# A change to a kernel

A Trainium2 kernel in raw Bass. Each change is traced through the code before it is run; then its result is given, and at the end why.

## The inputs

From the reference program:

~~~python
D_MODEL = 1024
BATCH = 1
SEQ = 512
DEPTH = 1
N_MIXERS = 4
N_SSD_LAYERS = (DEPTH + N_MIXERS - 1) // N_MIXERS
N_GLA_LAYERS = (DEPTH + N_MIXERS - 2) // N_MIXERS
N_RWKV_LAYERS = (DEPTH + N_MIXERS - 3) // N_MIXERS
N_S5_LAYERS = (DEPTH + N_MIXERS - 4) // N_MIXERS
DEEPNORM_ALPHA = (2 * DEPTH) ** 0.25
DEEPNORM_BETA = (8 * DEPTH) ** -0.25
LN_EPS = 1e-5
RMS_EPS = 1e-5
SSD_D_INNER = 2 * D_MODEL
SSD_HEAD_DIM = 64
SSD_N_HEADS = SSD_D_INNER // SSD_HEAD_DIM
SSD_N_GROUPS = 4
SSD_D_STATE = 128
SSD_CONV = 4
SSD_CHUNK = 64
SSD_CONV_DIM = SSD_D_INNER + 2 * SSD_N_GROUPS * SSD_D_STATE
SSD_IN_DIM = SSD_D_INNER + SSD_CONV_DIM + SSD_N_HEADS
GLA_N_HEADS = 4
GLA_D_K = D_MODEL // 2
GLA_D_V = D_MODEL
GLA_GATE_RANK = 16
GLA_TAU = 16.0
GLA_CHUNK = 64
GLA_IN_DIM = 2 * GLA_D_K + 2 * GLA_D_V + GLA_GATE_RANK
RWKV_HEAD_DIM = 64
RWKV_N_HEADS = D_MODEL // RWKV_HEAD_DIM
RWKV_DECAY_LORA = 64
RWKV_A_LORA = 64
RWKV_GATE_LORA = 160
RWKV_GN_EPS = 64e-5
TOP_K = 2
~~~

The reference program's inputs, by name, type and shape:

~~~text
x: float32 [1, 512, 1024]
c: float32 [1, 1024]
ada_w: float32 [1, 1024, 6144]
ada_b: float32 [1, 6144]
ln1_g: float32 [1, 1024]
ln1_b: float32 [1, 1024]
ln2_g: float32 [1, 1024]
ln2_b: float32 [1, 1024]
ssd_w_in: float32 [1, 1024, 5152]
ssd_conv_w: float32 [1, 4, 3072]
ssd_conv_b: float32 [1, 3072]
ssd_dt_bias: float32 [1, 32]
ssd_a_log: float32 [1, 32]
ssd_d: float32 [1, 32]
ssd_norm_g: float32 [1, 2048]
ssd_w_out: float32 [1, 2048, 1024]
gla_w_in: float32 [0, 1024, 3088]
gla_w_gate: float32 [0, 16, 512]
gla_b_gate: float32 [0, 512]
gla_norm_g: float32 [0, 1024]
gla_w_out: float32 [0, 1024, 1024]
rwkv_mu: float32 [0, 6, 1024]
rwkv_w_in: float32 [0, 3, 1024, 1024]
rwkv_w0: float32 [0, 1024]
rwkv_w_w1: float32 [0, 1024, 64]
rwkv_w_w2: float32 [0, 64, 1024]
rwkv_a0: float32 [0, 1024]
rwkv_w_a1: float32 [0, 1024, 64]
rwkv_w_a2: float32 [0, 64, 1024]
rwkv_w_g1: float32 [0, 1024, 160]
rwkv_w_g2: float32 [0, 160, 1024]
rwkv_k_k: float32 [0, 1024]
rwkv_k_a: float32 [0, 1024]
rwkv_r_k: float32 [0, 16, 64]
rwkv_gn_g: float32 [0, 1024]
rwkv_gn_b: float32 [0, 1024]
rwkv_w_out: float32 [0, 1024, 1024]
s5_w_in: float32 [0, 1024, 1024]
s5_a_re: float32 [0, 64, 64]
s5_a_im: float32 [0, 64, 64]
s5_log_dt: float32 [0, 64]
s5_b_re: float32 [0, 64, 64, 16]
s5_b_im: float32 [0, 64, 64, 16]
s5_c_re: float32 [0, 64, 16, 64]
s5_c_im: float32 [0, 64, 16, 64]
s5_d: float32 [0, 1024]
s5_w_glu: float32 [0, 1024, 2048]
s5_w_out: float32 [0, 1024, 1024]
moe_w_up: float32 [1, 16, 1024, 2048]
moe_w_down: float32 [1, 16, 1024, 1024]
router_w: float32 [1024, 16]
router_b: float32 [16]
~~~

## The kernel

This version passes the check below. Parts that the changes do not touch are left out, as marked.

~~~python
from contextlib import ExitStack
import numpy as np
import concourse.bass as bass
from concourse import mybir
F32 = mybir.dt.float32
F32R = mybir.dt.float32r
I32 = mybir.dt.int32
ALU = mybir.AluOpType
ACT = mybir.ActivationFunctionType
AX = mybir.AxisListType
ds = bass.ds
P = 128
D = 1024
T = 512
DC = D // P
TT = T // P
G = 4
HG = 8
HD = 64
NS = 128
DI = 2048
GW = DI // G
NTAP = 4
XBC = 2
NT = XBC + GW // P
# ... lines 26 to 33 left out
CONSTS = 16
# ... lines 35 to 37 left out
ROWS = 2 * T
BLOCKS = ROUNDS * E
def build(nc, x, c, ada_w, ada_b, ln1_g, ln1_b, ln2_g, ln2_b, w_in, conv_w, conv_b, dt_bias, a_log,
          d_skip, norm_g, w_out, w_up, w_down, router_w, router_b, out):
    ctx = ExitStack()
    with ctx:
        def space(stack, name, words, dtype):
            whole = stack.enter_context(nc.sbuf_tensor(name, [P, words], dtype))
            top = [0]
            def place(n, at=None):
                if at is None:
                    at = top[0]
                    top[0] += n
                assert at + n <= words, (name, at + n)
                return whole[:, at:at + n]
            place.top = top
# ... lines 54 to 60 stand in the diff
        before = place(P)
        iota = place(P)
        taps = place(120).rearrange("p (k j) -> p k j", k=5)
# ... lines 64 to 69 stand in the diff
        ccol = place(DC)
        cact = place(DC)
        onep = place(4)
        gmask = place(4)
        every8 = place(HG)
# ... lines 75 to 77 left out
        aneg = place(1)
        tok = place(TT * 96).rearrange("p (c s h) -> p c s h", c=TT, s=3)
        elast = place(HG * G * TT).rearrange("p (j n) -> p j n", j=HG)
        oacc = place(TT * D).rearrange("p (t n) -> p t n", t=TT)
# ... lines 82 to 88 left out
        both = place
        nblk_i = ctx.enter_context(nc.sbuf_tensor("nblk_i", [1, 2], I32))
        h2d = nc.dram_tensor("h2d", (T, D), F32).ap()
        ydram = nc.dram_tensor("ydram", (ROWS, D), F32).ap()
        half = ExitStack()
        place = space(half, "early", 8 * D, F32)
# ... lines 95 to 98 left out
        place = space(half, "raw", 2 * DC * D, F32)
# ... lines 100 to 102 left out
        place = space(half, "ssd_r", 2 * DC * T + 4 * D + 2 * 4 * T + G * T + HG, F32R)
        hin = place(2 * DC * T).rearrange("p (s k t) -> p s k t", s=2, k=DC)
        wsplit = place(4 * D).rearrange("p (u s n) -> p u s n", u=2, s=2)
        ysplit = place(2 * 4 * T).rearrange("p (s k t) -> p s k t", s=2, k=4)
        acg = place(G * T).rearrange("p (g t) -> p g t", g=G)
        every8r = place(HG)
        place = space(half, "ssd", 23724, F32)
# ... lines 110 to 115 left out
        yT = place(4 * T).rearrange("p (k t) -> p k t", k=4)
# ... lines 117 to 119 left out
        adaA = [a for k in range(4) for a in (place(2 * D, adaA_at + k * 2 * D), early[:, k, :])]
# ... lines 121 to 134 left out
        gtaps = place(5 * NT).rearrange("p (k j) -> p k j", k=5)
        gnd = place(8).rearrange("p (s j) -> p s j", s=2)
# ... lines 137 to 151 left out
        squares = [ebc[:, 0, :], ebc[:, 1, :]] + [mh[:, i].rearrange("p c t -> p (c t)") for i in range(2)]
        accA = place(2 * D, state_at)
        wdt = place(DC * 32, m_at).rearrange("p (k n) -> p k n", k=DC)
        dtsplit = [ysplit[:, part, 0, 0:DC * 32].rearrange("p (k n) -> p k n", k=DC) for part in range(2)]
        rows = place(2 * P, m_at + 256).rearrange("p (s n) -> p s n", s=2)
        dtv = [place(T, m_at + 512 * (i + 1)) for i in range(5)]
        stk = place(T, m_at + 512 * 6)
        half.close()
        half = ExitStack()
        place = space(half, "moe", 21000, F32)
# ... lines 162 to 169 left out
        place.top[0] = ring_at + 14 * D
# ... lines 171 to 196 left out
        place = space(half, "moe_r", 21200, F32R)
# ... lines 198 to 204 left out
        place = space(half, "moe_i", 2 * (BLOCKS + 2) + 2, I32)
# ... lines 206 to 209 left out
        ps = ctx.enter_context(nc.psum_tensor("ps", [P, 8, 512], F32))
        bank = lambda i: ps[:, i, :]
# ... lines 212 to 219 stand in the diff
        s_uh, s_ul, s_unit = sems("s_uh s_ul s_unit")
        s_cv0, s_tap, s_cv, s_silu, s_gtap, s_zc, s_zs = sems("s_cv0 s_tap s_cv s_silu s_gtap s_zc s_zs")
        s_cb, s_cbm, s_btr, s_btok, s_xtr, s_xdt, s_xw, s_gc = sems("s_cb s_cbm s_btr s_btok s_xtr s_xdt s_xw s_gc")
        s_st, s_stu, s_stm = sems("s_st s_stu s_stm")
        s_abc, s_seg, s_dec, s_e, s_m, s_ch = sems("s_abc s_seg s_dec s_e s_m s_ch")
        s_y, s_y1, s_yz, s_sq, s_sqs, s_ms = sems("s_y s_y1 s_yz s_sq s_sqs s_ms")
        s_var, s_sqrt, s_rs, s_yh, s_yl = sems("s_var s_sqrt s_rs s_yh s_yl")
        s_out, s_oacc, s_adau, s_bc, s_bcu = sems("s_out s_oacc s_adau s_bc s_bcu")
        s_adap, s_modt, s_rwp, s_rws, s_rwc, s_wo, s_prex, s_xfa, s_xfd, s_diag = sems("s_adap s_modt s_rwp s_rws s_rwc s_wo s_prex s_xfa s_xfd s_diag")
        s_n, s_fold, s_var1, s_sd1, s_shift, s_nrm, s_sum, s_lasth, s_lastl, s_row, s_done = sems("s_n s_fold s_var1 s_sd1 s_shift s_nrm s_sum s_lasth s_lastl s_row s_done")
        ld_zero, s_first, s_h2f, s_x1p, s_pool = sems("ld_zero s_first s_h2f s_x1p s_pool")
        s_h2t, s_h2tc, s_lg, s_mx, s_ex, s_mask, s_pos, s_nblk = sems("s_h2t s_h2tc s_lg s_mx s_ex s_mask s_pos s_nblk")
        s_wh, s_wl, s_wu = sems("s_wh s_wl s_wu")
        s_tab, s_tabc, s_sel, s_idxp, s_idx, s_gix, s_six, s_ready = sems("s_tab s_tabc s_sel s_idxp s_idx s_gix s_six s_ready")
        s_gate0, ld_h2, ld_g, ld_sc = sems("s_gate0 ld_h2 ld_g ld_sc")
        s_xgt, s_xeh, s_xel, s_gate, s_hid, s_hp, s_hTh, s_hTl, s_ye = sems("s_xgt s_xeh s_xel s_gate s_hid s_hp s_hTh s_hTl s_ye")
# ... lines 236 to 242 left out
        mod_bank = lambda p: (0, 7)[p % 2]
# ... lines 244 to 252 left out
        def groups(run, body, last):
            with run.Fori(0, G - 1) as g:
                body(g)
            last(G - 1)
        ZU, XU, OU = ZT, NT, 4
# ... lines 258 to 269 left out
            return 16 * (MU // RING) * b + 16 * (i // RING)
        @block.sync
# ... lines 272 to 288 stand in the diff
                    sp.wait_ge(s_ul, u - 1)
                sp.dma_start(stage[:, slot, :].rearrange("p (k n) -> p k n", k=DC), w_v[:, :, ds(col, P)]).then_inc(ld_u[slot], 16)
            def load_x(g, i):
                load_tile(unit_x(g, i), i % 2, g * NS + (COL_B, COL_C)[i] if i < XBC else g * GW + (COL_X + (i - XBC) * P))
            for i in range(NT):
                load_x(0, i)
            wo_v = w_out.rearrange("l (g k p) n -> p (l g) k n", p=P, k=4)
            def ada_piece(g, k):
                sp.wait_ge(s_adau, DC * g + max(k, 1))
                sp.dma_start(ada[:, k % 2, :], adaA_v[:, k, ds(g * D + 2 * D, D)]).then_inc(ld_ada[k % 2], 16)
            def load_bias(g):
                sp.dma_start(modr[:, ds(g, 1), :].rearrange("p a n -> p (a n)"),
                             ada_b[0:1, ds(g * D + 2 * D, D)].broadcast_to([P, D])).then_inc(ld_bg, 16)
            def mod_piece(k):
                if k == 2:
                    sp.wait_ge(s_silu, NT * G)
                elif k == 3:
                    sp.wait_ge(s_y, 4 * G)
                elif k == 4:
                    sp.wait_ge(s_ms, G)
                sp.dma_start(pieces[k], adaA_v[:, k, ds((G - 1) * D + 2 * D, D)]).then_inc(ld_adaA[k], 16)
# ... lines 310 to 446 left out
        def _(pool):
# ... lines 448 to 455 left out
            sel_of(causal, ALU.is_ge, 0, [[1, P]], -1).then_inc(s_const, 1)
            sel_of(before, ALU.is_ge, -1, [[1, P]], -1).then_inc(s_const, 1)
            sel_of(ident, ALU.is_equal, 0, [[1, P]], -1).then_inc(s_const, 1)
            sel_of(gmask, ALU.is_ge, 0, [[-HG, G]], 1).then_inc(s_const, 1)
            sel_of(earlier, ALU.is_ge, -1, [[1, 4], [-1, 4]], 0).then_inc(s_const, 1)
            sel_of(later, ALU.is_ge, -1, [[-1, 4], [1, 4]], 0).then_inc(s_const, 1)
            pool.wait_ge(s_const, 10)
            pool.affine_select(out=gmask, in_=gmask, compare_op=ALU.is_ge, fill=0.0, base=HG - 1,
                               pattern=[[HG, G]], channel_multiplier=-1).then_inc(s_const, 1)
            pool.memset(halves[0:2, :], 1.0).then_inc(s_const, 1)
            pool.wait_ge(s_const, 14)
            pool.affine_select(out=halves[0:2, :], in_=halves[0:2, :], compare_op=ALU.is_ge, fill=0.0, base=0,
                               pattern=[[1, P]], channel_multiplier=-HD).then_inc(s_const, 1)
            pool.wait_ge(s_const, 15)
            pool.affine_select(out=halves[0:2, :], in_=halves[0:2, :], compare_op=ALU.is_ge, fill=0.0, base=HD - 1,
                               pattern=[[-1, P]], channel_multiplier=HD).then_inc(s_const, 1)
            def unit_low(u, slot, to=None):
                to = wsplit[:, slot] if to is None else to
                pool.wait_ge(s_uh, u + 1)
                pool.tensor_tensor(to[:, 1, :], stage[:, slot, :], to[:, 0, :].bitcast(F32), ALU.subtract).then_inc(s_ul, 1)
            pool.wait_ge(s_dth, 1)
            pool.tensor_tensor(dtsplit[1], wdt, dtsplit[0].bitcast(F32), ALU.subtract).then_inc(s_dtl, 1)
            for k in range(0, DC, 2):
                pool.wait_ge(s_hinh, k + 1)
                pool.tensor_tensor(hin[:, 1, k, :], hraw[:, k % 4, :], hin[:, 0, k, :].bitcast(F32), ALU.subtract).then_inc(s_hinl, 1)
                if k == 4:
                    unit_low(0, 0)
            unit_low(1, 1)
            for i in range(2, XU):
# ... lines 485 to 493 stand in the diff
                    pool.wait_ge(s_y, 4 * g + (h - 4) // 2 + 1)
                pool.tensor_tensor(ch[:, h % 4, :], cT[:, P:], ebc[:, h % 2, P:], ALU.mult).then_inc(s_ch, 1)
            def turn(g, last):
                heads_after = {1: (0, 1), 2: (2,), 3: (3,), 4: (4, 5), 5: (6, 7)}
                for i in range(TU - (XU if last else 0)):
# ... lines 499 to 501 left out
                    if i == (5 if last else 7):
                        for q in (1, 2, 3):
                            pool.wait_ge(s_sq, 4 * g + q + 1)
                            if q > 1:
                                pool.wait_ge(s_sqs, 3 * g + q - 1)
                            pool.tensor_tensor(squares[0], squares[0], squares[q], ALU.add).then_inc(s_sqs, 1)
# ... lines 508 to 513 left out
            def gather(n):
                pool.wait_ge(s_idx, n + 1)
                pool.wait_ge(s_xgt, 2 * n)
                pool.tensor_copy(gix, idx[:, ds(n, 1), 0]).then_inc(s_gix, 1)
# ... lines 518 to 583 left out
        def _(act):
            act.sem_inc(s_e, 1)
            act.dma_start(rows[0:96, 0, :], conv_w.rearrange("a k (j p) -> (a k j) p", p=P)).then_inc(ld_small, 16)
            act.dma_start(rows[96:120, 0, :], conv_b.rearrange("a (j p) -> (a j) p", p=P)).then_inc(ld_small, 16)
# ... lines 588 to 593 stand in the diff
            act.dma_start(wdt, w_in.rearrange("l (k p) n -> p (l k) n", p=P)[:, :, COL_DT:COL_DT + 32]).then_inc(ld_wdt, 16)
            act.wait_ge(ld_c, 16)
            act.activation(cact, ccol, ACT.Silu).then_inc(s_cact, 1)
            def unit_high(u, slot, nth):
                act.wait_ge(ld_u[slot], 16 * nth)
                if not (isinstance(u, int) and u < 2):
                    act.wait_ge(s_unit, u - 1)
# ... lines 601 to 607 stand in the diff
                act.activation(hin[:, 0, k, :], hraw[:, k % 4, :], ACT.Identity).then_inc(s_hinh, 1)
                if k == 4:
# ... lines 610 to 612 left out
            act.activation(dtv[0][0:32], ps[0:32, 3, :], ACT.Identity, bias=dtb[0:32]).then_inc(s_prea, 1)
            act.wait_ge(s_pre, 1)
            act.activation(dtv[1][0:32], dtv[1][0:32], ACT.Exp, scale=-1.0).then_inc(s_prea, 1)
            act.wait_ge(s_pre, 2)
            act.activation(dtv[4][0:32], dtv[2][0:32], ACT.Ln).then_inc(s_prea, 1)
            def turn_unit(g, i):
                unit_high(TU * g + (XU + i), i % 2, TU // 2 * g + (XU // 2 + i // 2 + 1))
            def conv0(g, i):
                act.wait_ge(s_unit, unit_x(g, i) + 1)
                if i == 0:
                    act.wait_ge(s_gtap, 3 * g + 3)
                if i >= 2 or not (isinstance(g, int) and g == 0):
                    act.wait_ge(s_silu, NT * g + i - 1)
                act.activation(conv[:, i % 2, :], bank(i % 2), ACT.Identity, bias=gtaps[:, 4, i:i + 1],
                               scale=gtaps[:, 3, i:i + 1]).then_inc(s_cv0, 1)
            def silu(g, i):
                act.wait_ge(s_cv, NT * g + i + 1)
                to = bT if i == 0 else cT if i == 1 else xT[:, i - XBC, :]
                act.activation(to, conv[:, i % 2, :], ACT.Silu).then_inc(s_silu, 1)
            def zcopy(g, i):
                act.wait_ge(s_unit, unit_z(g, i) + 1)
                act.activation(yT[:, i, :], bank(i % 2), ACT.Identity).then_inc(s_zc, 1)
            def exps(g, h):
                act.wait_ge(s_seg, HG * g + h + 1)
                act.activation(seg[:, h % 2], seg[:, h % 2], ACT.Exp).then_inc(s_dec, 1)
                if h >= 2:
                    act.wait_ge(s_ch, HG * g + h - 1)
                act.activation(ebc[:, h % 2, :], bank(2 + h % 2), ACT.Exp).then_inc(s_e, 1)
            def square(g, q):
                act.wait_ge(s_yz, 4 * g + q + 1)
# ... lines 643 to 648 stand in the diff
                act.activation(btok, bank4(5), ACT.Identity).then_inc(s_btok, 1)
                act.wait_ge(s_yl, 4 * g + 1)
# ... lines 651 to 667 left out
                for j in range(2):
                    act.activation(yT[:, 2 * j:2 * j + 2, :], yT[:, 2 * j:2 * j + 2, :], ACT.Silu).then_inc(s_zs, 1)
# ... lines 670 to 674 left out
                if not last:
                    silu(g + 1, 0)
# ... lines 677 to 686 stand in the diff
                act.wait_ge(s_var, g + 2)
                act.activation(rstd4, rstd4, ACT.Sqrt).then_inc(s_sqrt, 1)
# ... lines 689 to 691 left out
                if last:
                    act.wait_ge(s_abc, HG * G)
                    for i in (6, 7):
                        act.wait_ge(ld_u[i % 2], 16 * (TU // 2 * g + (XU // 2 + i // 2 + 1)))
                        act.activation(wlate[i - 6][:, 0, :], stage[:, i % 2, :], ACT.Identity).then_inc(s_uh, 1)
                else:
# ... lines 698 to 701 left out
                    silu(g + 1, 4)
                    silu(g + 1, 5)
# ... lines 704 to 718 stand in the diff
            conv0(0, 4)
            turn_unit(0, 0)
# ... lines 721 to 725 left out
            act.activation(elast, elast, ACT.Exp).then_inc(s_el, 1)
            groups(act, lambda g: turn(g, False), lambda g: turn(g, True))
            def half_rows(h):
# ... lines 729 to 731 left out
                act.activation(preT[h % 4], bank4(turn_bank(h)), ACT.Identity).then_inc(s_h2tc, 1)
# ... lines 733 to 735 left out
            def fold_diagonals():
                act.wait_ge(s_rwp, 1)
                act.wait_ge(s_yz, 4 * G)
                act.wait_ge(s_y, 4 * G)
# ... lines 740 to 826 left out
            act.activation(lnr, lnr, ACT.Identity, scale=ALPHA).then_inc(s_fold, 1)
# ... lines 828 to 837 left out
            act.activation(rows2[:, 0, :], yblk, ACT.Identity).then_inc(s_lasth, 1)
            for t in range(TT):
                act.wait_ge(s_var1, TT + t + 1)
                act.activation(rstd[:, t:t + 1], mv[:, t, 1:2], ACT.Sqrt, bias=epsc).then_inc(s_sd1, 1)
                if t < TT - 1:
                    act.wait_ge(s_shift, TT + t + 1)
                    act.activation(first[t], first[t], ACT.Identity, scale=rstd[:, t:t + 1]).then_inc(s_nrm, 1)
        @block.vector
# ... lines 846 to 868 stand in the diff
                half = column_half(accA, n)
                dve.scalar_tensor_tensor(half, column_half(adaA[DC - 1], n), cact[:, DC - 1:DC], half, ALU.mult, ALU.add).then_inc(s_adaA, 1)
            modcol = lambda k, a: modc[:, 4 * (k // 2) + 2 * a + k % 2:4 * (k // 2) + 2 * a + k % 2 + 1]
            def hin_low(k):
                dve.wait_ge(s_hinh, k + 1)
                dve.tensor_tensor(hin[:, 1, k, :], hraw[:, k % 4, :], hin[:, 0, k, :].bitcast(F32), ALU.subtract).then_inc(s_hinv, 1)
            for k in range(DC):
# ... lines 876 to 883 stand in the diff
                dve.tensor_scalar(hraw[:, k % 4, :], bank(x_bank(k)), modcol(k, 1), modcol(k, 0),
                                  ALU.mult, ALU.add).then_inc(s_hraw, 1)
# ... lines 886 to 896 stand in the diff
                    s = NTAP - 1 - k
                    if n:
                        dve.wait_ge(s_tap, 2 * (NT * g + i) + n)
                    op = dve.scalar_tensor_tensor(conv[:, i % 2, s:], ps[:, i % 2, 0:T - s], gtaps[:, k, i:i + 1],
                                                  conv[:, i % 2, s:], ALU.mult, ALU.add)
                    op.then_inc(s_cv if n == 2 else s_tap, 1)
            def seg_head(g, h):
                dve.wait_ge(s_abc, HG * g + h + 1)
                if h >= 2:
                    dve.wait_ge(s_m, HG * g + h - 1)
                for k in range(TT):
                    a = gtok[:, k, 0, h:h + 1]
                    op = dve.tensor_scalar(seg[:, h % 2, k, :], ps[:, 2 + h % 2, k * P:(k + 1) * P], a, a, ALU.min, ALU.subtract)
                op.then_inc(s_seg, 1)
            def mix_head(g, h):
                dve.wait_ge(s_dec, HG * g + h + 1)
                if h == 0:
                    dve.wait_ge(s_cbm, g + 1)
# ... lines 915 to 917 left out
            def ada_piece(g, k):
                dve.wait_ge(ld_ada[k % 2], 16 * (4 * g + k // 2 + 1 + k % 2))
                if k == 0:
                    dve.tensor_scalar(acc, ada[:, 0, :], cact[:, 0:1], None, ALU.mult).then_inc(s_adau, 1)
# ... lines 922 to 959 left out
            def residual(n, t):
# ... lines 961 to 965 left out
                dve.wait_ge(s_oacc, 8 * (G - 1) + i + 2)
# ... lines 967 to 972 left out
            def skip(g, q):
# ... lines 974 to 977 left out
                dve.scalar_tensor_tensor(yt, xT[:, q, :], gnd[:, 1, q:q + 1], bank(6 + q % 2), ALU.mult, ALU.add).then_inc(s_y1, 1)
            def gate(g, q):
                yt = seg[:, q % 2].rearrange("p c t -> p (c t)")
# ... lines 981 to 986 stand in the diff
                dve.tensor_copy(gnd[:, 1, :], dskip[:, ds(4 * g, 4)]).then_inc(s_gc, 1)
                dve.wait_ge(s_gc, 4 * g + 3)
                dve.wait_ge(s_cb, g + 1)
                dve.tensor_tensor(cbm, bank4(4), causal.unsqueeze(1).broadcast_to([P, TT, P]), ALU.mult).then_inc(s_cbm, 1)
                for k in range(TT):
                    dve.wait_ge(s_xtr, TT * g + k + 1)
                    src = bank(x_banks[k]).rearrange("p (h n) -> p h n", h=HG)
                    col = lambda n: gtok[:, k, n, :].unsqueeze(2).broadcast_to([P, HG, HD])
                    dve.tensor_tensor(xdt[:, k, :].rearrange("p (h n) -> p h n", h=HG), src, col(1), ALU.mult).then_inc(s_xdt, 1)
                    if k < 3:
                        dve.tensor_tensor(xw[:, k, :].rearrange("p (h n) -> p h n", h=HG), src, col(2), ALU.mult).then_inc(s_xw, 1)
                dve.wait_ge(s_el, 1)
                dve.tensor_copy(gel, elast[:, :, ds(TT * g, TT)]).then_inc(s_gc, 1)
                dve.wait_ge(s_gc, 4 * g + 4)
                for h in range(HG):
# ... lines 1002 to 1006 left out
                if not last:
                    xbc_taps(g + 1)
                dve.wait_ge(s_m, HG * g + HG - 1)
                skip(g, 0)
                mix_head(g, HG - 1)
                dve.wait_ge(s_m, HG * g + HG)
# ... lines 1013 to 1015 left out
                if not last:
                    xbc_tile(g + 1, 0)
                    xbc_tile(g + 1, 1)
                skip(g, 2)
                gate(g, 2)
# ... lines 1021 to 1028 stand in the diff
                dve.wait_ge(s_ms, g + 1)
                dve.tensor_scalar(rstd4, ps[:, 4, 0:TT], 1.0 / GW, EPS, ALU.mult, ALU.add).then_inc(s_var, 1)
                if not last:
                    xbc_tile(g + 1, 3)
# ... lines 1033 to 1035 left out
                dve.reciprocal(rstd4, rstd4).then_inc(s_rs, 1)
                if not last:
                    xbc_tile(g + 1, 4)
                    ada_piece(g, 2)
                    ada_piece(g, 3)
                    xbc_tile(g + 1, 5)
# ... lines 1042 to 1044 left out
                if last:
                    router_weights()
                    dve.wait_ge(ld_x, 32 * TT)
# ... lines 1048 to 1052 left out
                for n in range(0 if last else 2):
                    for t in range(TT):
# ... lines 1055 to 1058 left out
                        if n == 0 and t == 0:
                            dve.wait_ge(ld_zero, 32)
                        o = oacc[:, t, n * 512:(n + 1) * 512]
                        dve.scalar_tensor_tensor(o, bank(out_bank(t)), rstd4[:, t:t + 1], o, ALU.mult, ALU.add).then_inc(s_oacc, 1)
                        if n and t in (1, 2):
                            gate_row(g, t - 1, t - 1)
# ... lines 1065 to 1073 stand in the diff
                pre[0] += 1
                op.then_inc(s_pre, 1)
                dve.wait_ge(s_pre, pre[0])
            step(dve.scalar_tensor_tensor(ev, v, -1.0, v, ALU.mult, ALU.max))
            dve.wait_ge(s_prea, 3)
# ... lines 1079 to 1091 stand in the diff
            dve.tensor_copy(stk[32:64], v)
            for k in range(TT):
                op = dve.tensor_tensor_scan(stk[0:32, k * P:(k + 1) * P], ones[0:32, :],
                                            cv[:, k * P:(k + 1) * P], 0.0, ALU.mult, ALU.add)
# ... lines 1096 to 1115 stand in the diff
            dve.tensor_copy(elast, ps[:, 4, 0:P].rearrange("p (j n) -> p j n", j=HG)).then_inc(s_tok, 1)
            xbc_tile(0, 5)
            dve.wait_ge(s_tok, 2)
            groups(dve, lambda g: turn(g, False), lambda g: turn(g, True))
            def scale(t):
                dve.wait_ge(s_sd1, t + 1)
                link(dve.reciprocal(rstd[:, t:t + 1], rstd[:, t:t + 1]))
# ... lines 1123 to 1128 left out
            def low(b, i):
                dve.wait_ge(s_wh, moe_unit(b, i) + 1)
                dve.tensor_tensor(wr[:, part_slot(i), 1, :], ring[i % RING], wr[:, part_slot(i), 0, :].bitcast(F32), ALU.subtract).then_inc(s_wl, 1)
# ... lines 1132 to 1307 left out
            def finish(t):
# ... lines 1309 to 1312 left out
                dve.reciprocal(rstd[:, t:t + 1], rstd[:, t:t + 1]).then_inc(s_shift, 1)
# ... lines 1314 to 1318 left out
            dve.wait_ge(ld_ln, 16 * 4)
# ... lines 1320 to 1325 left out
        def _(pe):
            mm = nc.tensor.matmul
            pe.wait_ge(s_const, CONSTS)
            def x_chunk(k):
# ... lines 1330 to 1356 stand in the diff
                return wsplit[:, slot, 0, :].rearrange("p (k n) -> p k n", k=k), wsplit[:, slot, 1, :].rearrange("p (k n) -> p k n", k=k)
            def tile(u, slot, to):
                pe.wait_ge(s_ul, u + 1)
                wh, wl = parts(slot, DC, P)
                for k in range(DC):
                    mm(to, wh[:, k, :], hin[:, 0, k, :], start=(k == 0), stop=False)
                    mm(to, wh[:, k, :], hin[:, 1, k, :], start=False, stop=False)
                    op = mm(to, wl[:, k, :], hin[:, 0, k, :], start=False, stop=(k == DC - 1))
                op.then_inc(s_unit, 1)
            def xbc_tile(g, i):
                if i >= 2:
                    pe.wait_ge(s_cv, NT * g + i - 1)
                elif not isinstance(g, int):
                    pe.wait_ge(s_zc, ZT * (g - 1) + i + 3)
                tile(unit_x(g, i), i % 2, bank(i % 2))
# ... lines 1372 to 1381 left out
            for k in range(DC):
                pe.wait_ge(s_hinv if k % 2 else s_hinl, k // 2 + 1)
                mm(ps[0:32, 3, :], dtsplit[0][:, k, :], hin[:, 0, k, :], start=(k == 0), stop=False)
# ... lines 1385 to 1401 stand in the diff
                mm(bank(2 + h % 2), every8r[:, h:h + 1].broadcast_to([P, P]),
                   acg[:, ds(g, 1), :].rearrange("p a t -> p (a t)"), start=True, stop=True).then_inc(s_abc, 1)
            def state_sum(g, k):
# ... lines 1405 to 1409 left out
                mm(bank(5), btok[:, k, :], xw[:, k, :], start=True, stop=True).then_inc(s_st, 1)
            def y_pair(g, q):
                pe.wait_ge(s_m, HG * g + 2 * q + 2)
                pe.wait_ge(s_ch, HG * g + 2 * q + 2)
# ... lines 1414 to 1426 left out
            def mod_piece(k):
                pe.wait_ge(ld_adaA[k], 16 * 2)
                for n in range(2):
                    op = mm(bank(2 + n), cact[:, k:k + 1].broadcast_to([P, P]), pieces[k][:, n * 512:(n + 1) * 512], start=(k == 0), stop=(k == DC - 1))
                    if k == DC - 1:
                        op.then_inc(s_bc, 1)
                if k < DC - 1:
                    op.then_inc(s_adap, 1)
            def project(n, t):
                i = n * TT + t
                if i == 0:
                    pe.wait_ge(s_zc, ZT * G)
                elif i == 2:
                    pe.wait_ge(s_var, G + 1)
                elif i >= 3:
                    pe.wait_ge(s_oacc, 8 * (G - 1) + 1 + i - 2)
                for kk in range(2):
                    if t == 0:
                        pe.wait_ge(s_ul, unit_o(G - 1, 2 * n + kk, True) + 1)
# ... lines 1446 to 1451 stand in the diff
                        mm(bank(wo_bank(i)), yh, wl, start=False, stop=False)
                        op = mm(bank(wo_bank(i)), yl, wh, start=False, stop=(k == 3))
                op.then_inc(s_wo, 1)
            def half_turned(h):
# ... lines 1456 to 1459 left out
                for k in range(4):
                    op = nc.tensor.transpose(ps[:, turn_bank(h), k * P:(k + 1) * P], xt[:, t, n * 512 + k * P:n * 512 + (k + 1) * P], ident)
                op.then_inc(s_h2t, 1)
            def half_logits(h):
# ... lines 1464 to 1467 left out
                for k in range(4):
                    op = mm(ps[:, 5, t * E:(t + 1) * E], preT[h % 4][:, k, :], rwc[:, 4 * n + k, :], start=(h == 0 and k == 0), stop=(h == 2 * TT - 1 and k == 3))
                op.then_inc(s_lg, 1)
            def fold_row(i):
                if i == 3:
                    pe.wait_ge(s_fold, 1)
                else:
                    pe.wait_ge(s_oacc, 8 * (G - 1) + 1 + (7, 6, 8)[i])
                pe.wait_ge(s_diag, i // 2 + 1)
                n = i % 2
                mm(bank(fold_bank[i]), ones, diag[i // 2][:, 4 * n:4 * n + 4, :].rearrange("p k n -> p (k n)"), start=True, stop=True).then_inc(s_rws, 1)
            def last_projection():
                pe.wait_ge(s_bcu, 2 * (G - 1) + 1)
                for a in range(2):
                    for k in range(DC):
                        r = (a * DC + k) * 32
# ... lines 1484 to 1493 stand in the diff
                project(0, 2)
                half_turned(0)
                project(0, 3)
                half_turned(1)
                project(1, 0)
                half_logits(0)
                half_turned(2)
                project(1, 1)
                half_logits(1)
                half_turned(3)
                project(1, 2)
                half_logits(2)
                half_turned(4)
                project(1, 3)
                half_logits(3)
                half_turned(5)
                half_logits(4)
                half_turned(6)
                half_logits(5)
                fold_row(0)
                fold_row(1)
                half_turned(7)
                half_logits(6)
                half_logits(7)
                fold_row(2)
                fold_row(3)
# ... lines 1520 to 1524 left out
            def turn(g, last):
# ... lines 1526 to 1562 left out
                if not last:
                    xbc_tile(g + 1, 0)
                    xbc_tile(g + 1, 1)
                if last:
                    last_projection()
# ... lines 1568 to 1588 stand in the diff
                    if q == 0:
                        pe.wait_ge(s_e, HG * g + HG + 1)
                    wh, wl = parts(q % 2, 2, 512)
                    for t in range(TT):
# ... lines 1593 to 1595 left out
                        for k2 in range(2):
                            k = 2 * kk + k2
                            mm(bank(out_bank(t)), ysplit[:, 0, k, tt], wh[:, k2, :], start=(k == 0), stop=False)
                            mm(bank(out_bank(t)), ysplit[:, 0, k, tt], wl[:, k2, :], start=False, stop=False)
                            op = mm(bank(out_bank(t)), ysplit[:, 1, k, tt], wh[:, k2, :], start=False, stop=(k == 3))
# ... lines 1601 to 1611 left out
            mm(ps[:, 7, 0:TT * E], before, mask.rearrange("p t e -> p (t e)"), start=False, stop=True).then_inc(s_pos, 1)
# ... lines 1613 to 1794 left out
~~~

## The check

Each version is built for the chip and then run in the instruction-level simulator with its race detector on. The run must end, and the outputs must be finite and agree with the reference within bounds. A version can fail by a data race, a semaphore race, a deadlock, NaN or inf, wrong values, a read of memory that it has not written, or a refusal by the build. The simulator fills memory that was never written with NaN and refuses most reads of bytes that still belong to an earlier tile. The race detector takes semaphore waits and drains, with what follows from them, as order. Queue order serves between TensorE's matmuls and transposes, except in the row-tile case below; on another engine it does not order a compute instruction's write after an earlier compute instruction's read, whatever the distance. It also counts as data races, when nothing orders them, two engines on one PSUM bank and 32-partition quadrant, reads included; two matmuls from different row tiles of one tiling mode into one bank and quadrant; and two Pool instructions in which different Q7 cores both read or both write the same 16 partitions, the cores being counted from each operand's start partition. A wait on an engine's compute instruction covers its earlier compute instructions. Most reads of SBUF or PSUM bytes last written under another tensor's name are refused, padding included.

## Change 1, to the kernel above

~~~diff
--- before.py
+++ after.py
@@ -54,7 +54,7 @@
             return place
         def sem(name):
             return ctx.enter_context(nc.semaphore(name))
-        place = space(ctx, "both", 10174 + TT, F32)
+        place = space(ctx, "both", 10190 + TT, F32)
         ident = place(P)
         ones = place(P)
         causal = place(P)
@@ -64,6 +64,7 @@
         normg32 = place(32)
         normg, ln1gc, ln1bc = normg32[:, 0:16], normg32[:, 16:24], normg32[:, 24:32]
         modc = place(2 * DC)
+        modb = place(2 * DC)
         rowa, rowb = modc[:, 0:DC], modc[:, DC:]
         sums2 = place(2 * E).rearrange("p (a e) -> p a e", a=2)
         dskip = place(16)
@@ -212,8 +213,8 @@
         bank4 = lambda i: ps[:, i, :].rearrange("p (c t) -> p c t", c=4)
         def sems(names):
             return [sem(n) for n in names.split()]
-        ld_c, ld_small, ld_x, ld_wdt, ld_b0, ld_bg, ld_ln, ld_r, ld_out = sems("ld_c ld_small ld_x ld_wdt ld_b0 ld_bg ld_ln ld_r ld_out")
-        s_const, s_cact, s_acc0, s_adaA, s_modp, s_rowp, s_rowc = sems("s_const s_cact s_acc0 s_adaA s_modp s_rowp s_rowc")
+        ld_c, ld_small, ld_x, ld_wdt, ld_bg, ld_ln, ld_r, ld_out = sems("ld_c ld_small ld_x ld_wdt ld_bg ld_ln ld_r ld_out")
+        s_const, s_cact, s_adaA, s_modp, s_rowp, s_rowc = sems("s_const s_cact s_adaA s_modp s_rowp s_rowc")
         s_xtp, s_hraw, s_hinh, s_hinl, s_hinv = sems("s_xtp s_hraw s_hinh s_hinl s_hinv")
         s_dth, s_dtl, s_dtp, s_dtv, s_pre, s_prea = sems("s_dth s_dtl s_dtp s_dtv s_pre s_prea")
         s_tokp, s_tok, s_el = sems("s_tokp s_tok s_el")
@@ -272,17 +273,15 @@
         def _(sp):
             sp.dma_start(ccol, c.rearrange("a (p k) -> p (a k)", k=DC)).then_inc(ld_c, 16)
             adaA_v = ada_w.rearrange("l (p k) n -> p (l k) n", k=DC)
-            for t in range(TT):
-                sp.dma_start(oacc[:, t, :], x[0, t * P:(t + 1) * P, :]).then_inc(ld_x, 16)
             for k in range(DC):
+                if k == DC - 2:
+                    for t in range(TT):
+                        sp.dma_start(oacc[:, t, :], x[0, t * P:(t + 1) * P, :]).then_inc(ld_x, 16)
                 if k < DC - 1:
                     sp.dma_start(adaA[k], adaA_v[:, k, 0:2 * D]).then_inc(ld_adaA[k], 16)
                 else:
                     for n in range(2):
                         sp.dma_start(column_half(adaA[k], n), column_half(adaA_v[:, k, 0:2 * D], n)).then_inc((ld_adaA[k], ld_ada[1])[n], 16)
-                if k == 0:
-                    sp.wait_ge(s_acc0, 2)
-                    sp.dma_start(accA[0:1, :], ada_b[0:1, 0:2 * D]).then_inc(ld_b0, 16)
             w_v = w_in.rearrange("l (k p) n -> p (l k) n", p=P)
             def load_tile(u, slot, col):
                 if not (isinstance(u, int) and u < 2):
@@ -485,9 +484,6 @@
                 unit_low(i, i % 2)
             pool.wait_ge(s_xtp, DC)
             pool.memset(oacc, 0.0).then_inc(s_const, 1)
-            pool.wait_ge(s_const, CONSTS + 1)
-            for a in range(2):
-                pool.dma_start(ydram.rearrange("(a t p) n -> p a t n", a=2, p=P)[:, a], oacc).then_inc(ld_zero, 16)
             def decayed_c(g, h):
                 pool.wait_ge(s_e, HG * g + h + 2)
                 if h >= 4:
@@ -588,6 +584,7 @@
             act.dma_start(rows[0:16, 1, :], norm_g.rearrange("a (j p) -> (a j) p", p=P)).then_inc(ld_small, 16)
             act.dma_start(rows[16:24, 1, :], ln1_g.rearrange("a (j p) -> (a j) p", p=P)).then_inc(ld_small, 16)
             act.dma_start(rows[24:32, 1, :], ln1_b.rearrange("a (j p) -> (a j) p", p=P)).then_inc(ld_small, 16)
+            act.dma_start(rows[32:48, 1, :], ada_b[:, 0:2 * D].rearrange("a (j p) -> (a j) p", p=P)).then_inc(ld_small, 16)
             act.dma_start(dsrow[0:2, :], d_skip.rearrange("a (j two) -> two (a j)", two=2)).then_inc(ld_small, 16)
             act.dma_start(dtb[0:32, :], dt_bias.rearrange("a h -> h a")).then_inc(ld_small, 16)
             act.dma_start(aneg[0:32, :], a_log.rearrange("a h -> h a")).then_inc(ld_small, 16)
@@ -601,7 +598,7 @@
                 act.activation(wsplit[:, slot, 0, :], stage[:, slot, :], ACT.Identity).then_inc(s_uh, 1)
             act.wait_ge(ld_wdt, 16)
             act.activation(dtsplit[0], wdt, ACT.Identity).then_inc(s_dth, 1)
-            act.wait_ge(ld_small, 16 * 8)
+            act.wait_ge(ld_small, 16 * 9)
             act.activation(aneg[0:32, :], aneg[0:32, :], ACT.Exp).then_inc(s_prea, 1)
             for k in range(DC):
                 act.wait_ge(s_hraw, k + 1)
@@ -643,6 +640,8 @@
                 if q == 0:
                     act.wait_ge(s_ch, HG * g + HG)
                 act.activation(squares[q], yT[:, q, :], ACT.Square).then_inc(s_sq, 1)
+            def y_high(g, q):
+                act.activation(ysplit[:, 0, q, :], yT[:, q, :], ACT.Identity, scale=gnd[:, 0, q:q + 1]).then_inc(s_yh, 1)
             def turn(g, last):
                 turn_unit(g, 1)
                 act.wait_ge(s_btr, g + 1)
@@ -677,10 +676,15 @@
                     conv0(g + 1, 1)
                     turn_unit(g, 7)
                     silu(g + 1, 1)
+                if last:
+                    y_high(g, 0)
+                    y_high(g, 1)
                 square(g, 2)
+                if last:
+                    y_high(g, 2)
                 square(g, 3)
-                for q in range(4):
-                    act.activation(ysplit[:, 0, q, :], yT[:, q, :], ACT.Identity, scale=gnd[:, 0, q:q + 1]).then_inc(s_yh, 1)
+                for q in range(3 if last else 0, 4):
+                    y_high(g, q)
                 if not last:
                     conv0(g + 1, 2)
                     turn_unit(g, 8)
@@ -704,15 +708,26 @@
                     turn_unit(g, 12)
                     turn_unit(g, 13)
                     turn_unit(g + 1, 0)
+            act.wait_ge(s_prea, 4)
+            act.wait_ge(s_pre, 3)
+            act.activation(dtv[2][0:32], dtv[4][0:32], ACT.Exp, scale=-1.0).then_inc(s_prea, 1)
             for i in range(2):
                 conv0(0, i)
                 unit_high(i + 2, i % 2, 2)
+            act.wait_ge(s_const, CONSTS + 1)
+            for a in range(2):
+                act.dma_start(ydram.rearrange("(a t p) n -> p a t n", a=2, p=P)[:, a], oacc).then_inc(ld_zero, 16)
+            act.wait_ge(s_pre, 8)
+            act.activation(ysplit[0:32, 0, 1, :], stk[0:32], ACT.Identity).then_inc(s_prea, 1)
+            act.wait_ge(s_pre, 9)
+            act.activation(dtv[1][0:32], dtv[1][0:32], ACT.Exp).then_inc(s_prea, 1)
             silu(0, 0)
             silu(0, 1)
             conv0(0, 2)
             unit_high(4, 0, 3)
-            act.wait_ge(s_pre, 10)
-            act.activation(dtv[1][0:32], dtv[1][0:32], ACT.Exp).then_inc(s_prea, 1)
+            act.wait_ge(s_dtv, 4)
+            for g in range(G):
+                act.activation(acg[0:64, g, :], ysplit[0:64, 0, 1, :].bitcast(F32), ACT.Identity, scale=gmask[0:64, g:g + 1]).then_inc(s_prea, 1)
             conv0(0, 3)
             unit_high(5, 1, 3)
             silu(0, 2)
@@ -846,23 +861,38 @@
         def _(dve):
             for s in (s_oacc, s_var, s_stu, s_adau, s_yl, s_bcu, s_ye):
                 dve.sem_inc(s, 1)
-            dve.memset(accA, 0.0).then_inc(s_acc0, 1)
-            dve.wait_ge(s_acc0, 1)
-            dve.memset(accA[32:33, D:2 * D], 1.0).then_inc(s_acc0, 1)
-            dve.memset(acg.bitcast(F32), 0.0)
-            dve.wait_ge(s_cact, 1)
-            dve.wait_ge(ld_b0, 16)
-            dve.wait_ge(s_rowp, 3)
-            dve.tensor_copy(taps, ps[:, 0, 0:120].rearrange("p (k j) -> p k j", k=5)).then_inc(s_rowc, 1)
-            dve.tensor_copy(normg32, ps[:, 0, 128:160]).then_inc(s_rowc, 1)
-            dve.tensor_copy(dskip, ps[:, 0, 192:208]).then_inc(s_rowc, 1)
+            def xbc_taps(g):
+                dve.tensor_copy(gtaps[:, :, 0:1], taps[:, :, ds(g + 16, 1)]).then_inc(s_gtap, 1)
+                dve.tensor_copy(gtaps[:, :, 1:2], taps[:, :, ds(g + 20, 1)]).then_inc(s_gtap, 1)
+                dve.tensor_copy(gtaps[:, :, 2:NT], taps[:, :, ds(4 * g, 4)]).then_inc(s_gtap, 1)
+                dve.wait_ge(s_gtap, 3 * g + 3)
+            dve.memset(acg.bitcast(F32), 0.0).then_inc(s_rowc, 1)
             dve.wait_ge(s_const, CONSTS)
             dve.tensor_copy(gmask[32:64, :], gmask[0:32, :]).then_inc(s_rowc, 1)
+            dve.tensor_reduce(every8, ident.rearrange("p (a j) -> p j a", j=HG), AX.X, ALU.add).then_inc(s_rowc, 1)
+            dve.wait_ge(s_rowc, 3)
+            dve.tensor_copy(every8r, every8).then_inc(s_rowc, 1)
+            dve.wait_ge(s_cact, 1)
             for k in range(DC - 1):
                 dve.wait_ge(ld_adaA[k], 16)
-                if k:
+                if k == 0:
+                    dve.tensor_scalar(accA, adaA[0], cact[:, 0:1], None, ALU.mult).then_inc(s_adaA, 1)
+                else:
                     dve.wait_ge(s_adaA, k)
-                dve.scalar_tensor_tensor(accA, adaA[k], cact[:, k:k + 1], accA, ALU.mult, ALU.add).then_inc(s_adaA, 1)
+                    dve.scalar_tensor_tensor(accA, adaA[k], cact[:, k:k + 1], accA, ALU.mult, ALU.add).then_inc(s_adaA, 1)
+                if k == DC - 3:
+                    pairs4 = lambda a: a.rearrange("p (q r) -> p q r", q=4)
+                    own = modb.rearrange("p (q a r) -> p a q r", q=4, a=2)
+                    dve.wait_ge(s_rowp, 3)
+                    dve.tensor_copy(taps, ps[:, 0, 0:120].rearrange("p (k j) -> p k j", k=5)).then_inc(s_rowc, 1)
+                    dve.tensor_copy(normg32, ps[:, 0, 128:160]).then_inc(s_rowc, 1)
+                    dve.tensor_copy(dskip, ps[:, 0, 192:208]).then_inc(s_rowc, 1)
+                    dve.tensor_copy(own[:, 0], pairs4(ps[:, 0, 160:168])).then_inc(s_rowc, 1)
+                    dve.tensor_scalar(own[:, 1], pairs4(ps[:, 0, 168:176]), 1.0, None, ALU.add).then_inc(s_rowc, 1)
+                    dve.wait_ge(s_rowc, 9)
+                    xbc_taps(0)
+                    dve.wait_ge(s_prea, 1)
+                    dve.tensor_scalar(aneg[0:32, :], aneg[0:32, :], -1.0, None, ALU.mult).then_inc(s_dtv, 1)
             dve.wait_ge(s_adaA, DC - 1)
             for n in range(2):
                 dve.wait_ge((ld_adaA[DC - 1], ld_ada[1])[n], 16)
@@ -876,8 +906,8 @@
                 p = k // 2
                 if k % 2 == 0:
                     dve.wait_ge(s_modp, p + 1)
-                    dve.tensor_copy(modc[:, 4 * p:4 * p + 4], ps[:, mod_bank(p), 160 + 4 * p:164 + 4 * p]).then_inc(s_rowc, 1)
-                    dve.wait_ge(s_rowc, 4 + p + 1)
+                    dve.tensor_tensor(modc[:, 4 * p:4 * p + 4], ps[:, mod_bank(p), 224 + 4 * p:228 + 4 * p], modb[:, 4 * p:4 * p + 4], ALU.add).then_inc(s_rowc, 1)
+                    dve.wait_ge(s_rowc, 9 + p + 1)
                 dve.wait_ge(s_xtp, k + 1)
                 if k >= 4:
                     dve.wait_ge(s_hinv if k % 2 else s_hinl, k // 2 - 1)
@@ -886,11 +916,6 @@
                 if k >= 2 and k % 2 == 0:
                     hin_low(k - 1)
             hin_low(DC - 1)
-            def xbc_taps(g):
-                dve.tensor_copy(gtaps[:, :, 0:1], taps[:, :, ds(g + 16, 1)]).then_inc(s_gtap, 1)
-                dve.tensor_copy(gtaps[:, :, 1:2], taps[:, :, ds(g + 20, 1)]).then_inc(s_gtap, 1)
-                dve.tensor_copy(gtaps[:, :, 2:NT], taps[:, :, ds(4 * g, 4)]).then_inc(s_gtap, 1)
-                dve.wait_ge(s_gtap, 3 * g + 3)
             def xbc_tile(g, i):
                 dve.wait_ge(s_cv0, NT * g + i + 1)
                 for n, k in enumerate((2, 1, 0)):
@@ -981,6 +1006,9 @@
                 dve.wait_ge(s_zs, 2 * g + q // 2 + 1)
                 dve.wait_ge(s_y1, 4 * g + q + 1)
                 dve.tensor_tensor(yT[:, q, :], yt, yT[:, q, :], ALU.mult).then_inc(s_yz, 1)
+            def y_low(g, q):
+                dve.wait_ge(s_yh, 4 * g + q + 1)
+                dve.scalar_tensor_tensor(ysplit[:, 1, q, :], yT[:, q, :], gnd[:, 0, q:q + 1], ysplit[:, 0, q, :].bitcast(F32), ALU.mult, ALU.subtract).then_inc(s_yl, 1)
             def turn(g, last):
                 dve.tensor_copy(gtok, tok[:, :, :, ds(HG * g, HG)]).then_inc(s_gc, 1)
                 dve.tensor_copy(gnd[:, 0, :], normg[:, ds(4 * g, 4)]).then_inc(s_gc, 1)
@@ -1021,8 +1049,7 @@
                 skip(g, 3)
                 gate(g, 3)
                 for q in range(4):
-                    dve.wait_ge(s_yh, 4 * g + q + 1)
-                    dve.scalar_tensor_tensor(ysplit[:, 1, q, :], yT[:, q, :], gnd[:, 0, q:q + 1], ysplit[:, 0, q, :].bitcast(F32), ALU.mult, ALU.subtract).then_inc(s_yl, 1)
+                    y_low(g, q)
                 if not last:
                     xbc_tile(g + 1, 2)
                 dve.wait_ge(s_oacc, 8 * g + 1)
@@ -1065,9 +1092,7 @@
                     if n == 0:
                         ada_piece(g, 6)
                         ada_piece(g, 7)
-            xbc_taps(0)
             dve.wait_ge(s_prea, 2)
-            dve.tensor_scalar(aneg[0:32, :], aneg[0:32, :], -1.0, None, ALU.mult).then_inc(s_dtv, 1)
             v, ev, uv, cv, lv = (a[0:32] for a in dtv)
             pre = [0]
             def step(op):
@@ -1079,13 +1104,11 @@
             step(dve.tensor_scalar(uv, ev, 1.0, None, ALU.add))
             step(dve.tensor_scalar(cv, uv, -1.0, None, ALU.add))
             step(dve.tensor_tensor(cv, ev, cv, ALU.subtract))
-            dve.wait_ge(s_prea, 4)
-            step(dve.reciprocal(uv, uv))
             xbc_tile(0, 0)
+            dve.wait_ge(s_prea, 5)
             step(dve.tensor_tensor(cv, cv, uv, ALU.mult))
             step(dve.tensor_tensor(cv, cv, lv, ALU.add))
             step(dve.scalar_tensor_tensor(v, v, 0.0, cv, ALU.max, ALU.add))
-            xbc_tile(0, 1)
             dve.wait_ge(s_dtv, 1)
             dve.tensor_scalar(cv, v, aneg[0:32, :], None, ALU.mult).then_inc(s_dtv, 1)
             dve.wait_ge(s_dtv, 2)
@@ -1096,20 +1119,13 @@
             step(op)
             acum3 = stk[0:32].rearrange("p (c t) -> p c t", t=P)
             step(dve.tensor_tensor(ev.rearrange("p (c t) -> p c t", t=P), acum3[:, :, P - 1:P].broadcast_to([32, TT, P]), acum3, ALU.subtract))
+            dve.wait_ge(s_prea, 6)
+            dve.tensor_tensor(ysplit[32:64, 0, 1, :], stk[0:32], ysplit[0:32, 0, 1, :].bitcast(F32), ALU.subtract).then_inc(s_dtv, 2)
+            xbc_tile(0, 1)
+            dve.wait_ge(s_prea, 7)
+            step(dve.tensor_tensor(stk[64:96], ev, v, ALU.mult))
             xbc_tile(0, 2)
-            split = ysplit[0:64, 0, 1, :]
-            dve.tensor_copy(split[0:32], stk[0:32]).then_inc(s_dtv, 1)
-            dve.wait_ge(s_dtv, 3)
-            dve.tensor_tensor(split[32:64], stk[0:32], split[0:32].bitcast(F32), ALU.subtract).then_inc(s_dtv, 1)
-            dve.wait_ge(s_dtv, 4)
-            for g in range(G):
-                dve.tensor_scalar(acg[0:64, g, :], split.bitcast(F32), gmask[0:64, g:g + 1], None, ALU.mult).then_inc(s_dtv, 1)
-            dve.tensor_reduce(every8, ident.rearrange("p (a j) -> p j a", j=HG), AX.X, ALU.add).then_inc(s_dtv, 1)
-            dve.wait_ge(s_dtv, 5 + G)
-            dve.tensor_copy(every8r, every8).then_inc(s_dtv, 1)
             xbc_tile(0, 3)
-            dve.wait_ge(s_prea, 5)
-            step(dve.tensor_tensor(stk[64:96], ev, v, ALU.mult))
             xbc_tile(0, 4)
             dve.wait_ge(s_tokp, 2)
             dve.tensor_copy(tok, ps[:, 5, 0:TT * 96].rearrange("p (c s h) -> p c s h", c=TT, s=3)).then_inc(s_tok, 1)
@@ -1330,27 +1346,27 @@
                 for t in range(TT):
                     op = nc.tensor.transpose(ps[:, x_bank(k), t * P:(t + 1) * P], oacc[:, t, k * P:(k + 1) * P], ident)
                 op.then_inc(s_xtp, 1)
-            pe.wait_ge(ld_small, 16 * 8)
+            pe.wait_ge(ld_small, 16 * 9)
             nc.tensor.transpose(ps[:, 0, 0:120], rows[0:120, 0, :], ident[0:120, 0:120]).then_inc(s_rowp, 1)
-            nc.tensor.transpose(ps[:, 0, 128:160], rows[0:32, 1, :], ident[0:32, 0:32]).then_inc(s_rowp, 1)
+            nc.tensor.transpose(ps[:, 0, 128:176], rows[0:48, 1, :], ident[0:48, 0:48]).then_inc(s_rowp, 1)
             mm(ps[:, 0, 192:208], halves[0:2, :], dsrow[0:2, :], start=True, stop=True).then_inc(s_rowp, 1)
             pe.wait_ge(ld_x, 16 * TT)
             for k in range(6):
                 x_chunk(k)
-            pe.wait_ge(s_rowc, 3)
+            pe.wait_ge(s_rowc, 9)
             for p in range(4):
                 if p == 0:
                     pe.wait_ge(s_adaA, DC)
                 elif p >= 2:
                     pe.wait_ge(s_adaA, DC + 1)
-                    pe.wait_ge(s_rowc, 4 + p - 1)
+                    pe.wait_ge(s_rowc, 9 + p - 1)
                 if p == 3:
                     for k in (6, 7):
                         pe.wait_ge(s_hraw, k - 5)
                         x_chunk(k)
                 for a in range(2):
                     for k in (2 * p, 2 * p + 1):
-                        col, j = 160 + 2 * a + k + 2 * p, a * DC + k
+                        col, j = 224 + 2 * a + k + 2 * p, a * DC + k
                         op = mm(ps[:, mod_bank(p), col:col + 1], accA[:, j * P:(j + 1) * P], ones[:, 0:1], start=True, stop=True)
                 op.then_inc(s_modp, 1)
             def parts(slot, k, n):
@@ -1385,17 +1401,19 @@
                 mm(ps[0:32, 3, :], dtsplit[0][:, k, :], hin[:, 1, k, :], start=False, stop=False)
                 op = mm(ps[0:32, 3, :], dtsplit[1][:, k, :], hin[:, 0, k, :], start=False, stop=(k == DC - 1))
             op.then_inc(s_dtp, 1)
-            for i in range(NT):
+            for i in range(NT - 1):
                 xbc_tile(0, i)
-            pe.wait_ge(s_dtv, 6 + G)
+            pe.wait_ge(s_prea, 7 + G)
+            pe.wait_ge(s_rowc, 4)
             acl = acg.rearrange("p g (c t) -> p (g c) t", t=P)
             for j in range(HG):
                 op = mm(ps[:, 4, j * 16:(j + 1) * 16], every8r[:, j:j + 1].broadcast_to([P, P]), acl[:, :, P - 1], start=True, stop=True)
             op.then_inc(s_tokp, 1)
-            pe.wait_ge(s_pre, 11)
+            pe.wait_ge(s_pre, 10)
             for k in range(TT):
                 op = nc.tensor.transpose(ps[:, 5, k * 96:(k + 1) * 96], stk[0:96, k * P:(k + 1) * P], ident[0:96, 0:96])
             op.then_inc(s_tokp, 1)
+            xbc_tile(0, NT - 1)
             def acum_rows(g, h):
                 if h >= 2:
                     pe.wait_ge(s_e, HG * g + h - 1 + 1)
@@ -1446,6 +1464,8 @@
                     part = wlast[2 * n + kk]
                     for k2 in range(2):
                         k = 2 * kk + k2
+                        if i == 0:
+                            pe.wait_ge(s_yl, 4 * (G - 1) + 2 + k)
                         wh, wl = (part[:, s, k2 * 512:(k2 + 1) * 512] for s in range(2))
                         yh, yl = (ysplit[:, s, k, t * P:(t + 1) * P] for s in range(2))
                         mm(bank(wo_bank(i)), yh, wh, start=(k == 0), stop=False)
@@ -1484,10 +1504,16 @@
                         op = nc.tensor.transpose(ps[:, 5, r:r + 32], modr[0:32, 1 + a, k * P:(k + 1) * P], ident[0:32, 0:32])
                 op.then_inc(s_modt, 1)
                 pe.wait_ge(s_e, HG * G + 1)
-                for k in range(2):
-                    mod_piece(k)
+                mod_piece(0)
+            def square_sums(g):
+                pe.wait_ge(s_cbm, g + 1)
+                pe.wait_ge(s_sqs, 3 * g + 3)
+                for t in range(TT):
+                    op = mm(ps[:, 4, t:t + 1], squares[0][:, t * P:(t + 1) * P], ones[:, 0:1], start=True, stop=True)
+                op.then_inc(s_ms, 1)
             def last_tiles():
                 project(0, 0)
+                square_sums(G - 1)
                 project(0, 1)
                 pe.wait_ge(s_rwp, 1)
                 mm(ps[:, 5, 0:2 * DC * E], ones, rwpb.rearrange("p a k e -> p (a k e)"), start=True, stop=True).then_inc(s_rws, 1)
@@ -1568,21 +1594,18 @@
                 y_pair(g, 2)
                 y_pair(g, 3)
                 if last:
+                    mod_piece(1)
                     mod_piece(2)
                 if not last:
                     xbc_tile(g + 1, 2)
                     xbc_tile(g + 1, 3)
-                pe.wait_ge(s_cbm, g + 1)
-                pe.wait_ge(s_sqs, 3 * g + 3)
-                for t in range(TT):
-                    op = mm(ps[:, 4, t:t + 1], squares[0][:, t * P:(t + 1) * P], ones[:, 0:1], start=True, stop=True)
-                op.then_inc(s_ms, 1)
-                if not last:
+                if last:
+                    last_tiles()
+                else:
+                    square_sums(g)
                     for i in range(4, NT):
                         xbc_tile(g + 1, i)
-                pe.wait_ge(s_yl, 4 * g + 5)
-                if last:
-                    last_tiles()
+                    pe.wait_ge(s_yl, 4 * g + 5)
                 for q in range(0 if last else OU):
                     n, kk = q // 2, q % 2
                     pe.wait_ge(s_ul, unit_o(g, q, last) + 1)
~~~

### Trace

1. The diff, hunk by hunk.
- "both" grows by 16 words for `modb`.
- `ld_b0` and `s_acc0` go.
- SP: the x loads move to k = 6, and the `ada_b` row load leaves `accA`.
- Pool: the wait on `CONSTS + 1` and the `ydram` zero DMAs go. `memset(oacc)` stays.
- ACT: `ada_b` goes to `rows[32:48, 1]`, and `ld_small` now counts 9 loads. `y_high` is added and reordered for the last group.
- ACT prologue: exp(-ln) into `dtv[2]`, the `ydram` DMAs behind `s_const`, a copy of `stk` to `ysplit`, and four scaled copies into `acg`.
- DVE prologue: no seed for `accA`, new `s_rowc` numbering up to 9, and `modb` through `own`. `xbc_taps(0)` and `aneg` move earlier.
- DVE dt chain: no reciprocal, and the xbc tiles are reordered. `y_low` is split out.
- PE: a 48-row transpose, mod columns at 224, a later last tile, `square_sums` and waits on `s_yl`.

2. Space. `modb` needs 2·8 = 16 words, and 10174 becomes 10190. The named region therefore has exactly the added words; 64 bytes per partition is small growth.

3. `accA` seeding. Old `accA` was zeroed and bias was loaded into row 0. Now k = 0 writes all of `accA` with `tensor_scalar(accA, adaA[0], cact[:, 0:1], ...)` after `ld_adaA[0]` and `s_cact`. Then k = 1 waits `s_adaA` 1, and so on to 7. Each element is written before any read.

4. Bias path. `rows[32:48, 1]` holds 2048 values as 16 rows of 128. After the transpose into columns 128:176, columns 160:168 hold shift and 168:176 hold scale. `own` views `modb` as (q a r), so `own[:, a, q, r]` is word 4q + 2a + r. `modcol(k, a)` reads 4·(k//2) + 2a + k%2, the same word. The old 1.0 in row 32 is replaced by the `1.0` add on `own[:, 1]`. The values match.

5. `s_rowc` counting. memset is 1, gmask 2, every8 3, every8r 4, taps 5, normg32 6, dskip 7, and own copies 8 and 9. DVE waits 9, then 9 + p + 1 after the pth mod addition. PE waits 9 before writing the mod columns of bank 0, and 9 + p - 1 for p = 2, 3 (10, 11), which are met by p = 0 and p = 1. The counts agree.

6. dt chain, `s_pre`. The steps are ev 1, uv 2, cv 3, cv 4, product 5, sum 6, v 7, scan 8, ev 9, product into `stk[64:96]` 10. ACT waits 3 before overwriting `dtv[2]`; step 3, `tensor_scalar(cv, uv, -1.0, ...)`, is the last DVE read of the old `uv`. ACT waits 8 for `stk` and 9 before exponentiating `dtv[1]`. PE waits 10. These line up.

7. dt chain, `s_prea`. aneg is 1, dtv[0] 2, Exp 3, Ln 4, exp(-ln) 5, stk copy 6, Exp 7, four acg writes 8 to 11. DVE waits 5, 6, 7, and PE waits 7 + 4 = 11. `s_dtv` reaches 1 with aneg, 2 with cv, and 4 with `.then_inc(s_dtv, 2)`, which ACT waits for. No count is short. The subtraction into `ysplit[32:64]` has both inputs starting in quadrant 0.

8. The moved `ydram` DMAs. ACT now runs, in order:
`conv0(0, 0)`, `unit_high(2, 0, 2)`, `conv0(0, 1)`, `unit_high(3, 1, 2)`, then `act.wait_ge(s_const, CONSTS + 1)`.
Who supplies 17? By the waits at 10, 14 and 15 the constants fill the count: the gmask select must be the tenth, its second select 13, the halves memset 14, and the two halves selects 15 and 16. The seventeenth is `pool.memset(oacc, 0.0).then_inc(s_const, 1)`; the old Pool wait on `CONSTS + 1` used it the same way, directly after that memset.

9. What stands before that memset on Pool? `for i in range(2, XU): unit_low(i, i % 2)`, then `pool.wait_ge(s_xtp, DC)`. `ZU, XU, OU = ZT, NT, 4` and NT = 2 + 512/128 = 6, so i runs 2, 3, 4, 5. `unit_low` does `pool.wait_ge(s_uh, u + 1)`: 3, 4, 5, 6.

10. `s_uh` at the ACT wait. `unit_high(u)` adds one per unit. Units 0 and 1 stand in prologue lines partly left out, and their order is fixed by Pool's `unit_low(0, 0)` and `unit_low(1, 1)`. The printed loop gives 2 and 3. The value is 4. Unit 4 is issued by `unit_high(4, 0, 3)`, which is printed after the `s_const` wait, behind both silus and `conv0(0, 2)`. Unit 5 is later still.

11. Running it: Pool finishes `unit_low(3)` with `s_uh` = 4, then asks for 5 at i = 4. ACT has passed `unit_high(3)` and asks for `s_const` 17. Pool cannot reach the memset without 5, and ACT cannot give 5 without the memset. Could another engine raise `s_uh` to 5? Its increments belong to high parts: `unit_high` on ACT, and the `wlate` copies in the last turn, also on ACT and later. Could `s_const` reach 17 elsewhere? Every other Pool increment is in the first 16, and a further early one would have let the old wait pass before the memset. The cycle is closed.

12. Does anything rescue it by queue behaviour? A wait on ACT's instruction stream holds all later ACT instructions, since the ScalarE queue is strict FIFO in the Trainium skill's PSUM page. `unit_high(4)` cannot slip ahead. In the old code the wait on 17 stood on Pool after its own memset, so no such circle existed.

13. Does a fault come before this point? ACT's conv0 needs `s_gtap` 3, which `xbc_taps(0)` gives early. DVE's wait on `s_prea` 1 needs `ld_wdt`, `ld_small` 144 and the copies before; nine loads give 144. ACT's exp(-ln) waits on `s_pre` 3, which needs only `s_prea` 3. The prologue advances to the circle.

14. Later places, briefly. For the last group, `y_high` 0 and 1 follow the gates, and `project(0, 0)` waits `s_yl` 12 + 2 + k, with one preset, so each k has its low part. `square_sums` now follows `project(0, 0)`. None of these is reached.

15. Weighing: the ACT wait for `s_const` 17 and the Pool wait for `s_uh` 5 hold each other on every schedule, before any output. The other traced counts agree. The forecast is a deadlock in the prologue.

Verdict before the run: it deadlocks (chance of passing: 3 in 100).

### Result

The version deadlocked.

~~~text
DeadlockException: Deadlock detected!
simulate(): machine quiescent with 8 timeline(s) still parked — deadlock:
  Core 0: PL waits for ACT, ACT waits for PL.
  The program has branches, so an instruction said to be still to come may never run.
  Core 0: PL is stuck at I-622 (TensorTensor, kernel.py:474): s_uh (Sem128) is 4 and must be >= 5. ACT I-1080 (Activation, kernel.py:598) would add 1, but comes 10 instructions after I-1065, where ACT is stuck; 23 more instructions would add to it.
  Core 0: ACT is stuck at I-1065 (DMACopy, kernel.py:719): s_const (Sem108) is 16 and must be >= 17. PL I-626 (Memset, kernel.py:486) would add 1, but comes 2 instructions after I-622, where PL is stuck.
  Core 0: SP is stuck at I-5397 (FusedRegOps, just before kernel.py:289): s_ul (Sem129) is 4 and must be >= 5. PL I-622 (TensorTensor, kernel.py:474) would add 1, but PL is stuck at it; 23 more instructions would add to it.
  Core 0: PE is stuck at I-3343 (EventSemaphore, just before kernel.py:1378): s_cv (Sem133) is 1 and must be >= 2. DVE I-1963 (TensorScalarPtr, kernel.py:925) would add 1, but comes 4 instructions after I-1956, where DVE is stuck; 10 more instructions would add to it.
  Core 0: DVE is stuck at I-1956 (EventSemaphore, just before kernel.py:1123): s_prea (Sem124) is 5 and must be >= 6. ACT I-1068 (Activation, kernel.py:721) would add 1, but comes 2 instructions after I-1065, where ACT is stuck; 5 more instructions would add to it.
~~~

## Trying a fix

Steps 8 to 11 found this fault. PL I-622 needs `s_uh` 5, held at 4. ACT I-1065 needs `s_const` 17, held at 16. This repair places the `s_const` wait behind `unit_high(5, 1, 3)`, since Pool's loop also asks for `s_uh` 6. Both DMAs stay on ACT.

~~~diff
--- before.py
+++ after.py
@@ -715,7 +715,4 @@
                 conv0(0, i)
                 unit_high(i + 2, i % 2, 2)
-            act.wait_ge(s_const, CONSTS + 1)
-            for a in range(2):
-                act.dma_start(ydram.rearrange("(a t p) n -> p a t n", a=2, p=P)[:, a], oacc).then_inc(ld_zero, 16)
             act.wait_ge(s_pre, 8)
             act.activation(ysplit[0:32, 0, 1, :], stk[0:32], ACT.Identity).then_inc(s_prea, 1)
@@ -731,4 +728,7 @@
             conv0(0, 3)
             unit_high(5, 1, 3)
+            act.wait_ge(s_const, CONSTS + 1)
+            for a in range(2):
+                act.dma_start(ydram.rearrange("(a t p) n -> p a t n", a=2, p=P)[:, a], oacc).then_inc(ld_zero, 16)
             silu(0, 2)
             conv0(0, 4)
~~~

With units 4 and 5 made high before the wait, `s_uh` reaches 6, and Pool can finish its four low parts and the memset without further help from ACT. The DMAs still follow the memset, and DVE's wait for `ld_zero` 32 still guards the first use of `oacc`. No count or space total changes. The remaining risk is a fault in the reordered last group, whose bank map and some Pool lines are left out. Chance of passing: 82 in 100.

The patched version passed the check.

The run confirms that the circle between ACT and Pool is gone and that the reordered last group passes; the patched version was not run on a chip. The patch cures the fault and leaves both DMAs on ACT. It gives up the place that the change chose for them, which could never be passed: they now stand behind both silus and the `acg` copies, and `silu(0, 2)` waits for the memset. Behind `turn_unit(0, 0)` is another place, untried.

## Why change 1 failed

A wait may stand on an engine only if the increment that it asks for needs nothing which that engine gives later. The rule comes from the code: each engine passes its waits in program order. Before the change the zero DMAs and their wait stood on Pool, after Pool's own memset, so ACT did not wait for it between units 3 and 4. These are real semaphore waits, so a chip would hang too (not run).

The trace in hindsight. Steps 8 to 11 decide the case and hold. Step 8 inferred the first ten `s_const` increments from the waits at 10, 14 and 15, some of their lines being left out, and step 10 placed units 0 and 1 partly in left-out lines; the message settles both. Step 13 holds: `s_prea` stood at 5, so the DVE chain had got past its first waits. The later counts of step 14 were not reached in the failing run; the patched version leaves those lines alone and passes.

To carry over. When a DMA and its semaphore wait move from the engine that makes the increment to another engine, list what the producer must wait for before that increment, directly or through other engines, and check that the new waiter supplies none of it after its wait.
